# Four feed-forward blocks with attention and stick-breaking mixers on 512 tokens

A Trainium2 kernel in raw Bass, and a series of changes to it. Each change is traced through the code, then its result is given.

The kernel keeps the activations in `X` and streams 359 weight units through four `raw` slots. SP loads a unit, the Scalar engine rounds it into `w_hi` and adds to `hi_done`, and GpSimd writes the remainder `w_lo` and adds to `lo_done`. TensorE multiplies with the high and low parts and adds to `unit_done` for each finished unit; the Vector and Scalar engines then scale, activate, split and update the results. In the stick-breaking mixer, `stick_scores`, `cumulate` and `weigh` handle one head after another while units of the output projection are worked in between. Engines are ordered only by semaphore counts, where count u + 1 on `hi_done`, `lo_done` or `unit_done` stands for unit u.

## The inputs

The reference program's inputs, by name, type and shape:

~~~text
x: float32 [1, 512, 1024]
n1_g: float32 [1, 1024]
ffn1_w_in: float32 [1, 1024, 5632]
ffn1_w_out: float32 [1, 2816, 1024]
n2_g: float32 [1, 1024]
w_in: float32 [1, 1024, 4936]
rel_bias: float32 [1, 8, 257]
w_branch_a: float32 [1, 512, 1024]
w_branch_b: float32 [1, 512, 1024]
w_out: float32 [1, 1024, 1024]
n3_g: float32 [1, 1024]
ffn2_w_in: float32 [1, 1024, 5632]
ffn2_w_out: float32 [1, 2816, 1024]
nf_g: float32 [1024]
l0_ff1_norm_2: float32 [1024]
l0_ff1_w_in_2: float32 [1024, 5632]
l0_ff1_w_out_2: float32 [2816, 1024]
l0_mix_norm_2: float32 [1024]
l0_sb_w_qkv_2: float32 [1024, 3072]
l0_sb_q_norm_2: float32 [64]
l0_sb_k_norm_2: float32 [64]
l0_sb_w_o_2: float32 [1024, 1024]
l0_ff2_norm_2: float32 [1024]
l0_ff2_w_in_2: float32 [1024, 5632]
l0_ff2_w_out_2: float32 [2816, 1024]
l1_ff1_norm_2: float32 [1024]
l1_ff1_w_in_2: float32 [1024, 5632]
l1_ff1_w_out_2: float32 [2816, 1024]
l1_mix_norm_2: float32 [1024]
l1_lru_w_in_2: float32 [1024, 2048]
l1_lru_conv_w_2: float32 [4, 1024]
l1_lru_conv_b_2: float32 [1024]
l1_lru_w_r_2: float32 [16, 64, 64]
l1_lru_b_r_2: float32 [1024]
l1_lru_w_i_2: float32 [16, 64, 64]
l1_lru_b_i_2: float32 [1024]
l1_lru_lambda_2: float32 [1024]
l1_lru_w_o_2: float32 [1024, 1024]
l1_ff2_norm_2: float32 [1024]
l1_ff2_w_in_2: float32 [1024, 5632]
l1_ff2_w_out_2: float32 [2816, 1024]
~~~

## The kernel

This version passes the check below. Parts that the changes do not touch are left out, as marked.

~~~python
from contextlib import ExitStack
import numpy as np
import concourse.bass as bass
from concourse import mybir
F32, F32R, BF16 = mybir.dt.float32, mybir.dt.float32r, mybir.dt.bfloat16
ACT, ALU = mybir.ActivationFunctionType, mybir.AluOpType
P = 128
TOK = 512
D = 1024
DT = D // P
FT = 2816 // P
QT = TOK // P
HD = 64
HEADS = 8
SB_HEADS = 16
CHUNK = 64
TOPK = min(256, TOK // 4)
EPS = 1e-6
NSLOT = 4
AHEAD = 2
UK = 8
DOWN = [(0, 8), (8, 16), (16, FT)]
UP_UNITS, DOWN_UNITS = 2 * FT, len(DOWN) * DT
PROJ_UNITS, GATE_UNITS, QKV_UNITS, OUT_UNITS = 23, 3 * DT, 3 * DT, DT
FFN_UNITS = UP_UNITS + DOWN_UNITS
U_FFN1 = 0
U_PROJ = U_FFN1 + FFN_UNITS
U_GATE = U_PROJ + PROJ_UNITS
U_OUT = U_GATE + GATE_UNITS
U_FFN2 = U_OUT + OUT_UNITS
U_FFN3 = U_FFN2 + FFN_UNITS
U_QKV = U_FFN3 + FFN_UNITS
U_SBO = U_QKV + QKV_UNITS
U_FFN4 = U_SBO + OUT_UNITS
UNITS = U_FFN4 + FFN_UNITS
FFN_BASE = [U_FFN1, U_FFN2, U_FFN3, U_FFN4]
FFN_RES, MIX_RES = [0, 2, 3, 5], [1, 4]
S_START, S_FFN1, S_MIX1, S_FINAL, S_FFN3, S_MIX2 = range(6)
T_START, T_FFN1, T_MIX1, T_FINAL, T_FFN3, T_MIX2 = range(6)
G_FINAL = 6
FFN_STAT = [S_START, S_MIX1, S_FINAL, S_MIX2]
FFN_INPUT = [T_START, T_MIX1, T_FINAL, T_MIX2]
KI, QI, KB, VB, QB, QA, KA, VA = range(8)
PROJ = [(KI, 0)] + [(QI, t) for t in range(4)] + [(what, t) for t in range(4) for what in (QA, KA, VA)] + [
    (KB, 0), (VB, 0), (QB, 0), (QB, 1), (QB, 2), (QB, 3)]
PROJ_ALONE = 8
ROPE = [n for n, (what, _) in enumerate(PROJ) if what in (KI, QI, KB, QB)]
VALUES = [n for n, (what, _) in enumerate(PROJ) if what in (VA, VB)]
QUERY = (QI, QB, QA)
STORED = {KI: 0, QI: 1, QA: 5, KA: 9, VA: 13, KB: 17, VB: 18, QB: 19}
AGAIN = (U_GATE + NSLOT - 1) // NSLOT * NSLOT
QUARTER = HD // 8
PARTNER = [*range(QUARTER, 2 * QUARTER), *range(QUARTER), *range(2 * QUARTER, 32)]
INDEX = [(t, i) for t in range(4) for i in range(1, QT)]
INDEX_AT = [(2, 7), (3, 2), (3, 6), (4, 2), (4, 6), (5, 2), (5, 5), (6, 1), (6, 4), (6, 7), (7, 2), (7, 5)]
ROUNDS = TOPK // 8
TOP_EACH = 2
STEPS = [(0, i, c) for c in range(4) for i in range(QT)] + [(1, i, c) for i in range(QT) for c in range(4)]
HALF = len(STEPS) // 2
HEADS_OF = [[(2 * c, 2 * c + 1) for c in range(4)], [(c, 4 + (c ^ 1)) for c in range(4)]]
GROUPS = 2 * QT
LAST_STEP = len(STEPS) + 1
BETWEEN = len(PROJ) - PROJ_ALONE + 2 * DT
# ... lines 64 to 70 left out
STARTS = [next(t for t in range(2 * LAST_STEP + 2) if filled(t) > UK * n) for n in range(BETWEEN)]
ENDS = [next(t for t in range(2 * LAST_STEP + 2) if filled(t) >= UK * (n + 1)) for n in range(BETWEEN)]
def turned_in(m):
    first = [PROJ_ALONE - 1] if m == 0 else []
    return first + [PROJ_ALONE + n for n in range(len(PROJ) - PROJ_ALONE)
                    if (ENDS[n] + 2) // 2 == m and PROJ_ALONE + n in VALUES]
FAR = -1e30
OUTSIDE = -3.0e38
TAKEN = -3.2e38
TAKEN_BELOW = -3.1e38
def program(nc, weights, consts, consts_b, ropes, rel, gain_cols, head_gains, x, out):
    with ExitStack() as ctx:
        build(nc, ctx, weights, consts, consts_b, ropes, rel, gain_cols, head_gains, x, out)
def build(nc, ctx, weights, consts, consts_b, ropes, rel, gain_cols, head_gains, x, out):
    size = {F32: 4, F32R: 4, BF16: 2}
    fixed = [(nc.sbuf_base + 63) // 64 * 64]
    def place(name, shape, dt=F32, where=fixed):
        tensor = nc.alloc_sbuf_tensor_at(name, shape, dt, offset=where[0])
        where[0] += (int(np.prod(shape[1:])) * size[dt] + 31) // 32 * 32
        assert where[0] <= nc.sbuf_usable_end
        return tensor
# ... lines 92 to 102 left out
    X = place("x_sb", [P, DT, TOK])
# ... lines 104 to 113 left out
    mean_head_r, minus_upto_r, minus_ones_r = (const_r[:, n, :] for n in range(3))
    region = (fixed[0] + 511) // 512 * 512
    at = [region]
    h_hi = place("h_hi", [P, FT, TOK], F32R, at)
    h_lo = place("h_lo", [P, FT, TOK], F32R, at)
    scratch = place("scratch", [P, 7, TOK], F32, at)
    at = [region]
    first_squares = place("first_squares", [P, DT, TOK], F32, at)
    to_round = place("to_round", [P, 3, P], F32, at)
    at = [region]
    qa = place("qa", [P, 2, TOK], F32, at)
    ka = place("ka", [P, 2, TOK], F32, at)
    va = place("va", [P, 2, QT, P], F32, at)
    bias = place("bias", [P, HEADS, TOK], F32, at)
    rope = place("rope", [P, 2, TOK], F32, at)
    qb = place("qb", [P, 4, TOK], F32, at)
    kb = place("kb", [P, TOK], F32, at)
    vb = place("vb", [P, QT, P], F32, at)
    mask = [place(f"mask{i}", [P, P * (i + 1)], F32, at) for i in range(QT)]
# ... lines 133 to 148 left out
    def gate(j):
        return gates[:, (j + 12) % 16, :]
    width = [TOK - P * j for j in range(QT)]
    col = [0, width[0], width[0] + width[1] + width[3], width[0] + width[1]]
    SBW = sum(width)
# ... lines 154 to 160 left out
    sp = [place(f"sp_{part}", [P, SBW], F32R, at) for part in ("hi", "lo")]
    sb_w = [place(f"sb_w_{part}", [P, SBW], F32R, at) for part in ("hi", "lo")]
    qk_sq = [[place(f"q_sq_{part}", [P, TOK], F32R, at) for part in ("hi", "lo")]]
    assert at[0] <= region + 2 * FT * TOK * 4
    at = [region + 2 * FT * TOK * 4 + 2 * TOK * 4]
    qk_sq += [[place(f"k_sq_{part}", [P, TOK], F32R, at) for part in ("hi", "lo")]]
    PS = ctx.enter_context(nc.psum_tensor("ps", [P, 8, TOK], F32))
    ps_flat = PS[:, :, :].rearrange("p b n -> p (b n)")
    names = """hi_done lo_done unit_done consts_in to_round_in gains_in head_gains_in rope_in bias_in cols_ready
        x_updated x_normed sq_done ssq_zeroed ssq_done ms_done rms_done rstd_ready
        sq2_done ssq2_zeroed ssq2_done ms2_done r1_made m2_scaled rms2_done r2_made
        xn_hi_done xn_lo_done gate_scaled silu_done up_scaled h_made h_hi_done h_lo_done
        tables_scaled plain_made rope_sined rope_cosed rope_turned rope_added
        wi_made ki_twice wt_turned wt_copied v_made v_turned v_copied
        idx_done relu_done idx_added score_ready top_found top_taken mask_ready bias_ready
        s_done s_biased p_made inv_made p_normed p_turned pt_copied pv_done o_hi_done
        o_lo_done gate_in gate_sig branch_gated merged m_hi_done m_lo_done
        qk_made qk_sq_done qk_sq_hi qk_sq_split qk_ms qk_ln qk_inv qk_normed qk_hi qk_split sv_made sv_turned sv_hi sv_split so_main
        z_done abs_done e_done l_done sp_done sp_hi_done sp_split cum_done
        w_done w_hi_done w_split sb_pv so_hi_done so_lo_done stored""".split()
    S = {name: ctx.enter_context(nc.semaphore(name)) for name in names}
    raw_landed = [ctx.enter_context(nc.semaphore(f"raw_landed{s}")) for s in range(NSLOT)]
    x_landed = [ctx.enter_context(nc.semaphore(f"x_landed{k}")) for k in range(DT)]
    def evacuated_1(n):
        what, t = PROJ[n]
        if n in ROPE:
            return S["rope_cosed"], ROPE.index(n) + 1
        if n in VALUES:
            return S["v_made"], VALUES.index(n) + 1
        return S["plain_made"], 2 * t + 1 + (what == KA)
    def evacuated_between(n):
        if n < len(PROJ) - PROJ_ALONE:
            return evacuated_1(PROJ_ALONE + n)
        return S["gate_in"], n + PROJ_ALONE - len(PROJ) + 1
    def unit_between(n):
        return U_PROJ + PROJ_ALONE + n
    def evacuated_2(n):
        t, c = divmod(n, 3)
        return (S["sv_made"], t + 1) if c == 2 else (S["qk_made"], 2 * t + c + 1)
    block = ctx.enter_context(nc.Block())
    @block.sync
    def _(sp):
        def load(u, s):
            sp.dma_start(raw[s][:, :, :], weights[u]).then_inc(raw_landed[s], 16)
        def load_next(turn, s):
            sp.wait_ge(S["lo_done"], NSLOT * turn + (s + 1 - NSLOT))
            load(NSLOT * turn + s, s)
        load(0, 0)
        sp.dma_start(gains[:, :, :], gain_cols).then_inc(S["gains_in"], 16)
        for k in range(DT):
            sp.dma_start(X[:, k, :], x[:, k, :]).then_inc(x_landed[k], 16)
            if k == 5:
                load(1, 1)
        load(2, 2)
        sp.dma_start(const[:, :, :], consts[:, 0:2]).then_inc(S["consts_in"], 16)
        sp.dma_start(to_round[:, :, :], consts[:, 3:6]).then_inc(S["to_round_in"], 16)
        sp.dma_start(const_b[:, :, :], consts_b).then_inc(S["consts_in"], 16)
        load(3, 3)
        sp.dma_start(head_gain[:, 0:2], head_gains).then_inc(S["head_gains_in"], 16)
        with sp.Fori(1, U_PROJ // NSLOT) as it:
            for s in range(NSLOT):
                load_next(it, s)
        for n, (what, t) in enumerate(PROJ):
            sp.wait_ge(S["lo_done"], U_PROJ + n + 1 - NSLOT)
            s = (U_PROJ + n) % NSLOT
            sp.dma_start(raw[s][:, :, :], weights[U_PROJ + STORED[what] + t]).then_inc(raw_landed[s], 16)
        for u in range(U_GATE, AGAIN):
            sp.wait_ge(S["lo_done"], u + 1 - NSLOT)
            load(u, u % NSLOT)
        with sp.Fori(AGAIN // NSLOT, UNITS // NSLOT) as it:
# ... lines 231 to 234 left out
        for n in range(DT):
            sp.wait_ge(S["x_updated"], DT * FFN_RES[3] + n + 1)
            sp.dma_start(out[:, n, :], X[:, n, :]).then_inc(S["stored"], 16)
        sp.wait_ge(S["stored"], 16 * DT)
    @block.gpsimd
    def _(pool):
        def rest(turn, s):
            pool.wait_ge(S["hi_done"], NSLOT * turn + (s + 1))
            nc.gpsimd.tensor_tensor(w_lo[s][:, :, :], raw[s][:, :, :], w_hi[s][:, :, :].bitcast(F32),
                                    ALU.subtract).then_inc(S["lo_done"], 1)
        with pool.Fori(0, UNITS // NSLOT) as it:
            for s in range(NSLOT):
                rest(it, s)
        for s in range(UNITS % NSLOT):
            rest(UNITS // NSLOT, s)
    @block.tensor
    def _(pe):
        def unit(u, s, outs, tiles, before=None, start=True, stop=True, part=None):
            k0, k1 = part or (0, len(tiles))
            if k0 == 0:
                pe.wait_ge(S["lo_done"], u + 1)
            for k in range(k0, k1):
                hi, lo = tiles[k]
                if before:
                    before(k)
                opens = start and (k == 0 or outs[k] != outs[k - 1])
                ends = stop and (k == len(tiles) - 1 or outs[k] != outs[k + 1])
                to = PS[:, outs[k], :]
                pe.matmul(to, w_hi[s][:, k, :], hi, start=opens, stop=False)
                pe.matmul(to, w_hi[s][:, k, :], lo, start=False, stop=False)
                last = pe.matmul(to, w_lo[s][:, k, :], hi, start=False, stop=ends)
            if k1 == len(tiles):
                last.then_inc(S["unit_done"], 1)
        xn = [(xn_hi[:, k, :], xn_lo[:, k, :]) for k in range(DT)]
        def mean_square(stat):
            pe.wait_ge(S["ssq_done"], DT * (stat + 1))
            pe.matmul(PS[:, mean_bank(stat), :], mean_all, ssq[:, :], start=True, stop=True)\
              .then_inc(S["ms_done"], 1)
        def first_unit_waits(t, stat):
            def before(k):
                if k == DT - 1 and stat != S_START:
                    mean_square(stat)
                    if stat == S_FINAL:
                        pe.wait_ge(S["ssq2_done"], DT)
                        pe.matmul(PS[:, 5, :], mean_all, scratch[:, 0, :], start=True, stop=True)\
                          .then_inc(S["ms2_done"], 1)
                pe.wait_ge(S["xn_lo_done"], DT * t + k + 1)
            return before
        def bank_left(residuals, bank):
            pe.wait_ge(S["x_updated"], DT * (residuals - 1) + DT - 3 + bank)
        def ffn_up(n):
            def tile(F, j, before=None):
                u = FFN_BASE[n] + 2 * F
                for g in range(2):
                    if n and isinstance(F, int):
                        bank_left(FFN_RES[n], 2 * j + g)
                    unit(u + g, (FFN_BASE[n] + 2 * j + g) % NSLOT, [2 * j + g] * UK, xn, before if g == 0 else None)
            def first_mean(k):
                if k == 1:
                    pe.wait_ge(S["consts_in"], 32)
                    mean_square(S_START)
            tile(0, 0, first_unit_waits(FFN_INPUT[n], FFN_STAT[n]))
            tile(1, 1, first_mean if n == 0 else None)
            with pe.Fori(1, FT // 2) as it:
                for j in range(2):
                    pe.wait_ge(S["h_made"], 2 * it + (FT * n + j - 1))
                    tile(2 * it + j, j)
        def residual(u0, kinds, tiles, ready, freed, freed0):
            def body(it):
                for j in range(4):
                    pe.wait_ge(freed, 4 * it + (freed0 + j - 3))
                    for c, (k0, k1) in enumerate(kinds):
                        n_u = 4 * len(kinds)
# ... lines 308 to 313 left out
        def ffn_down(n):
            def ready(k):
                if k == 0:
                    pe.wait_ge(S["h_lo_done"], FT * n + FT - 1)
                if k == FT - 1:
                    pe.wait_ge(S["h_lo_done"], FT * n + FT)
            pe.wait_ge(S["h_made"], FT * n + FT - 1)
            freed, freed0 = (S["x_updated"], DT * FFN_RES[n]) if n else (S["ssq_done"], DT * S_FFN1)
            residual(FFN_BASE[n] + UP_UNITS, DOWN,
                     [(h_hi[:, k, :], h_lo[:, k, :]) for k in range(FT)], ready, freed, freed0)
        def index_scores(p):
# ... lines 325 to 330 left out
            for a in range(2):
                rows = slice(HD * a, HD * a + HD)
                pe.matmul(PS[:, 4 + a, 0:P * (i + 1)], qi[rows, t, P * i:P * (i + 1)],
                          ki[rows, 0:P * (i + 1)], start=True, stop=True).then_inc(S["idx_done"], 1)
        def projection_1():
            for n in range(PROJ_ALONE):
                if n < 4:
                    bank_left(FFN_RES[0] + 1, n)
                if n >= 4:
                    pe.wait_ge(*evacuated_1(n - 4))
                u = U_PROJ + n
                for k in range(UK):
                    unit(u, u % NSLOT, [n % 4] * UK, xn, first_unit_waits(T_FFN1, S_FFN1) if n == 0 else None,
                         part=(k, k + 1))
                    if (n, k) == (2, 0):
                        pe.wait_ge(S["wi_made"], 1)
                        for i in range(QT):
                            last = pe.transpose(PS[:, 6, 8 * i:8 * i + 8],
                                                scratch[HD:HD + HEADS, 6, P * i:P * (i + 1)],
                                                ident[HD:HD + HEADS, HD:HD + HEADS])
                        last.then_inc(S["wt_turned"], 1)
                    if (n, k) in INDEX_AT:
                        index_scores(INDEX_AT.index((n, k)))
        def turn_values_1(n):
            v = VALUES.index(n)
            pe.wait_ge(S["v_made"], v + 1)
            for i in range(QT):
                last = pe.transpose(PS[:, 7, P * i:P * (i + 1)], v_flat[:, P * i:P * (i + 1)], ident)
            last.then_inc(S["v_turned"], 1)
        def between(t):
            for g in range(filled(t - 1), filled(t)):
# ... lines 362 to 368 left out
        def scores(m):
# ... lines 370 to 377 left out
            for a in range(2):
                rows = slice(HD * a, HD * a + HD)
                t = c % 2 if br == 0 else HEADS_OF[1][c][a] % 4
                pe.matmul(PS[:, 4 + a, 0:P * (i + 1)], q[rows, t, P * i:P * (i + 1)],
                          k[rows, 0:P * (i + 1)], start=True, stop=True).then_inc(S["s_done"], 1)
        def turn_weights(n):
            br, i, c = STEPS[n]
# ... lines 385 to 392 left out
        def weigh_values(n):
# ... lines 394 to 400 left out
            for j in range(i + 1):
                for a in range(2):
# ... lines 403 to 406 left out
                    last = pe.matmul(PS[to, group % 2, at:at + P], v, p_t[:, a, P * j:P * (j + 1)],
                                     start=(j == 0), stop=(j == i))
            last.then_inc(S["pv_done"], 1)
        def attention_1():
            pe.wait_ge(S["relu_done"], 2 * len(INDEX))
# ... lines 412 to 428 left out
            def last_group(k):
                if k == 4:
                    pe.wait_ge(S["o_lo_done"], GROUPS)
# ... lines 432 to 437 left out
        def mixer_out_1():
            pe.wait_ge(S["gate_in"], 2 * DT)
            pe.wait_ge(S["merged"], DT - 1)
            residual(U_OUT, [(0, DT)], [(m_hi[:, k, :], m_lo[:, k, :]) for k in range(DT)],
                     lambda k: pe.wait_ge(S["m_lo_done"], k + 1), S["x_updated"], DT * MIX_RES[0])
        def project(k0, k1):
            for g in range(k0, k1):
# ... lines 445 to 447 left out
                unit(U_QKV + n, (U_QKV + n) % NSLOT, [4 + n % 2] * UK, xn,
                     first_unit_waits(T_FFN3, S_FFN3) if n == 0 else None, part=(k, k + 1))
        def head_mean_square(t, c):
            pe.wait_ge(S["qk_sq_split"], 2 * t + c + 1)
            if t == 0 and c == 0:
                pe.wait_ge(S["rms_done"], S_FFN3 + 1)
            if t and c == 0:
                pe.wait_ge(S["sv_split"], 2 * t)
# ... lines 456 to 460 left out
        def turn_values(t):
            pe.wait_ge(S["sv_made"], t + 1)
            pe.wait_ge(S["qk_ln"], 2 * t + 1)
            for i in range(QT):
                last = pe.transpose(PS[:, 6, P * i:P * (i + 1)], scratch[:, 6, P * i:P * (i + 1)], ident)
            last.then_inc(S["sv_turned"], 1)
        def three(out, a, b, start):
            pe.matmul(out, a[0], b[0], start=start, stop=False, skip_group_check=True)
            pe.matmul(out, a[0], b[1], start=False, stop=False, skip_group_check=True)
            return pe.matmul(out, a[1], b[0], start=False, stop=True, skip_group_check=True)
        def stick_scores(h):
            r, b = HD * (h % 2), h // 2 % 2
            pe.wait_ge(S["qk_split"], 2 * (h // 2) + 2)
            if h == 0:
                pe.wait_ge(S["x_updated"], DT * (FFN_RES[2] + 1))
            else:
                pe.wait_ge(S["w_done"], h)
# ... lines 478 to 480 left out
                      [q[r:r + HD, b, P * j:TOK] for q in sb_q], j < 3)
            for j in (0, 2):
                pe.matmul(ps_flat[:, col[j]:col[j] + P], ident_b, far_b,
                          start=False, stop=True, skip_group_check=True)
            apart = col[3] - col[1]
            two = ps_flat[:, col[1]:col[1] + 2 * apart].rearrange("p (b n) -> p b n", n=apart)[:, :, 0:P]
            pe.matmul(two, ident_b, far_b.unsqueeze(1).broadcast_to([P, 2, P]),
                      start=False, stop=True, skip_group_check=True).then_inc(S["z_done"], 1)
        def cumulate(h):
            for part, ready in ((sp[0], S["sp_hi_done"]), (sp[1], S["sp_split"])):
                pe.wait_ge(ready, h + 1)
                for j in range(QT):
                    for k in range(j, QT):
                        to = col[j] + P * (k - j)
                        last = pe.matmul(ps_flat[:, to:to + width[k]], (minus_upto_r if k == j else minus_ones_r),
                                         part[:, col[k]:col[k] + width[k]],
                                         start=False, stop=True, skip_group_check=True)
            last.then_inc(S["cum_done"], 1)
        def weigh(h):
            pe.wait_ge(S["w_split"], h + 1)
            pe.wait_ge(S["sv_split"], h + 1)
            if h:
                pe.wait_ge(S["so_lo_done"], h)
            for j in range(QT):
                for part in sb_w:
                    last = pe.matmul(PS[:, 3, P * j:TOK], sb_v[:, h // 2 % 2, h % 2, j, :],
                                     part[:, col[j]:col[j] + width[j]], start=(j == 0 and part is sb_w[0]),
                                     stop=True, skip_group_check=True)
            last.then_inc(S["sb_pv"], 1)
        so = [(so_hi[:, k, :], so_lo[:, k, :]) for k in range(DT)]
        def out_part(n, k0, k1):
            unit(U_SBO + n, (U_SBO + n) % NSLOT, [(n + 4) % 8] * DT, so,
                 lambda k: pe.wait_ge(S["so_lo_done"], 2 * k + 2), part=(k0, k1))
        def mixer_2():
            pairs = SB_HEADS // 2
# ... lines 516 to 520 left out
            for h in range(SB_HEADS):
# ... lines 522 to 525 left out
                if not odd:
# ... lines 527 to 531 left out
                    else:
                        pe.wait_ge(*evacuated_2(3 * pairs - 1))
                        out_part(1, 0, pairs - 2)
                        out_part(3, 0, 4)
# ... lines 536 to 540 left out
                else:
                    pe.wait_ge(S["sv_split"], 2 * pairs)
                    out_part(2, 0, pairs - 2)
                    out_part(0, pairs - 2, pairs - 1)
# ... lines 545 to 555 left out
                elif more:
                    out_part(0, 4, pairs - 2)
            for n in range(1, 4):
                out_part(n, pairs - 2, pairs - 1)
            weigh(SB_HEADS - 1)
            for n in range(4):
                out_part(n, pairs - 1, pairs)
            for n in range(4, DT):
                out_part(n, 0, DT)
        ffn_up(0)
        ffn_down(0)
        projection_1()
        attention_1()
        merge()
        mixer_out_1()
        ffn_up(1)
        ffn_down(1)
        ffn_up(2)
        ffn_down(2)
# ... lines 575 to 578 left out
    def _(act):
        def copy(dst, src):
            return nc.scalar.activation(dst, src, ACT.Copy)
        def round_weights(u, s, turn):
            act.wait_ge(raw_landed[s], 16 * turn + 16)
            if not (isinstance(u, int) and u < NSLOT):
                act.wait_ge(S["unit_done"], u + (1 - NSLOT))
            copy(w_hi[s][:, :, :], raw[s][:, :, :]).then_inc(S["hi_done"], 1)
        def ahead(u):
            if u + AHEAD < UNITS:
                round_weights(u + AHEAD, (u + AHEAD) % NSLOT, (u + AHEAD) // NSLOT)
        def ahead_in_loop(it, per, u0, j):
            v = u0 + j + AHEAD
            round_weights(per * it + v, v % NSLOT, (per // NSLOT) * it + v // NSLOT)
        def root_mean_square(stat):
            act.wait_ge(S["ms_done"], stat + 1)
            nc.scalar.activation(scratch[:, 6, :], PS[:, mean_bank(stat), :], ACT.Sqrt, bias=eps_col[:, 0:1])\
              .then_inc(S["rms_done"], 1)
            if stat == S_FINAL:
                act.wait_ge(S["m2_scaled"], 1)
                nc.scalar.activation(scratch[:, 5, :], scratch[:, 4, :], ACT.Sqrt, bias=eps_col[:, 0:1])\
                  .then_inc(S["rms2_done"], 1)
        def first_square(k):
            nc.scalar.activation(first_squares[:, k, :], X[:, k, :], ACT.Square).then_inc(S["sq_done"], 1)
        def square(k, b, stat, n_before):
            if not isinstance(n_before, int) or n_before >= 2:
                act.wait_ge(S["ssq_done"], n_before + (DT * stat - 1))
            nc.scalar.activation(scratch[:, 4 + b, :], X[:, k, :], ACT.Square).then_inc(S["sq_done"], 1)
            if stat == S_FINAL:
                act.wait_ge(S["ssq2_done"], n_before)
                nc.scalar.activation(scratch[:, 1, :], X[:, k, :], ACT.Square,
                                     scale=gains[:, G_FINAL, bass.ds(k, 1)]).then_inc(S["sq2_done"], 1)
        def round_input(k, t):
            nc.scalar.activation(xn_hi[:, k, :], X[:, k, :], ACT.Copy, scale=gains[:, t, bass.ds(k, 1)])\
              .then_inc(S["xn_hi_done"], 1)
        def ffn_up(n):
            def tile(F, j, first=False):
                u = FFN_BASE[n] + 2 * F if isinstance(F, int) else None
                if first:
                    ahead(u)
                    if n == 0:
                        ahead(u + 1)
                    root_mean_square(FFN_STAT[n])
                    if n:
                        ahead(u + 1)
                elif u is not None:
                    ahead(u)
                    ahead(u + 1)
                f = FT * n + F if isinstance(F, int) else F + FT * n
                act.wait_ge(S["gate_scaled"], f + 1)
                nc.scalar.activation(scratch[:, j, :], scratch[:, j, :], ACT.Silu).then_inc(S["silu_done"], 1)
                act.wait_ge(S["h_made"], f + 1)
                copy(h_hi[:, F, :], scratch[:, 2 + j, :]).then_inc(S["h_hi_done"], 1)
            tile(0, 0, first=True)
            tile(1, 1)
            with act.Fori(1, FT // 2) as it:
                for j in range(2):
                    ahead_in_loop(it, 4, FFN_BASE[n], 2 * j)
                    ahead_in_loop(it, 4, FFN_BASE[n], 2 * j + 1)
                    tile(2 * it + j, j)
        def residual(u0, per, r, t, stat):
            with act.Fori(0, 2) as it:
                for j in range(4):
                    for c in range(per):
                        ahead_in_loop(it, 4 * per, u0, j * per + c)
                    tail(4 * it + j, j % 2, r, t, stat)
        def tail(k, b, r, t, stat):
            act.wait_ge(S["x_updated"], k + (DT * r + 1))
            square(k, b, stat, k)
            round_input(k, t)
        def projection_1():
            act.wait_ge(S["unit_done"], U_PROJ)
            act.dma_start(rope[:, :, :], ropes).then_inc(S["rope_in"], 16)
            runs = bass.AP(rel.tensor, 1, [[1, P], [rel.shape[1], HEADS], [1, TOK]])
            act.dma_start(bias[:, :, :], runs).then_inc(S["bias_in"], 16)
            for n in range(PROJ_ALONE):
                ahead(U_PROJ + n)
                if n == 0:
                    root_mean_square(S_FFN1)
                if n == 1:
                    act.wait_ge(S["rope_added"], 1)
                    act.dma_start(ki[HD:P, :], ki[0:HD, :]).then_inc(S["ki_twice"], 16)
                for p in index_in(n):
                    t, i = INDEX[p]
                    if p >= 2:
                        act.wait_ge(S["idx_added"], 2 * p - 2)
                    for a in range(2):
                        act.wait_ge(S["idx_done"], 2 * p + a + 1)
                        nc.scalar.activation(scratch[:, 2 * (p % 2) + a, 0:P * (i + 1)],
                                             PS[:, 4 + a, 0:P * (i + 1)], ACT.Relu).then_inc(S["relu_done"], 1)
        def copy_values(n):
# ... lines 670 to 673 left out
            dst = vb[:, :, :] if v == 4 else va[:, v % 2, :, :]
            copy(dst, PS[:, 7, :].rearrange("p (i n) -> p i n", i=QT)).then_inc(S["v_copied"], 1)
        def round_group(g):
            act.wait_ge(S["pv_done"], 4 * g + 4)
# ... lines 678 to 683 left out
        def attention_1():
            for m in range(LAST_STEP + 1):
# ... lines 686 to 690 left out
                if m < len(STEPS):
                    W = P * (STEPS[m][1] + 1)
# ... lines 693 to 698 left out
                if 1 <= m <= len(STEPS):
                    W = P * (STEPS[m - 1][1] + 1)
# ... lines 701 to 708 left out
            def sigmoids(n):
                for j in (2 * n, 2 * n + 1):
                    act.wait_ge(S["gate_in"], j + 1)
                    nc.scalar.activation(gate(j), gate(j), ACT.Sigmoid).then_inc(S["gate_sig"], 1)
# ... lines 713 to 719 left out
        def mixer_2():
# ... lines 721 to 742 left out
            def round_out(h):
                r = HD * (h % 2)
                act.wait_ge(S["sb_pv"], h + 1)
                copy(so_hi[r:r + HD, h // 2, :], PS[r:r + HD, 3, :]).then_inc(S["so_hi_done"], 1)
# ... lines 747 to 756 left out
            for h in range(SB_HEADS):
# ... lines 758 to 760 left out
                if h:
                    act.wait_ge(S["w_split"], h)
                nc.scalar.activation(sb_e[:, :], ps_flat[:, 0:SBW], ACT.Abs).then_inc(S["abs_done"], 1)
                act.wait_ge(S["abs_done"], h + 1)
                nc.scalar.activation(sb_e[:, :], sb_e[:, :], ACT.Exp, scale=-1.0).then_inc(S["e_done"], 1)
# ... lines 766 to 777 left out
                act.wait_ge(S["cum_done"], h + 1)
                nc.scalar.activation(sb_e[:, :], ps_flat[:, 0:SBW], ACT.Exp).then_inc(S["w_done"], 1)
                if not odd and more:
                    head_rms(t + 1, 0)
                for n in rounded_behind(h):
                    ahead(U_QKV + n - AHEAD)
            round_out(SB_HEADS - 1)
            for k in range(DT):
                if k + 2 < DT:
                    ahead(U_SBO + k + 2)
                tail(k, k % 2, MIX_RES[1], T_MIX2, S_MIX2)
        round_weights(0, 0, 0)
        for k in range(DT):
            act.wait_ge(x_landed[k], 16)
            if k == 0:
                act.wait_ge(S["gains_in"], 16)
            round_input(k, T_START)
            if k == 5:
                round_weights(1, 1, 0)
        for k in range(DT):
            first_square(k)
        act.wait_ge(S["cols_ready"], 2)
        ffn_up(0)
        residual(FFN_BASE[0] + UP_UNITS, len(DOWN), FFN_RES[0], T_FFN1, S_FFN1)
        projection_1()
        attention_1()
        merge()
        residual(U_OUT, 1, MIX_RES[0], T_MIX1, S_MIX1)
        ffn_up(1)
        residual(FFN_BASE[1] + UP_UNITS, len(DOWN), FFN_RES[1], T_FINAL, S_FINAL)
# ... lines 808 to 814 left out
    def _(dve):
        def multiply(dst, p, q):
            return nc.vector.tensor_tensor(dst, p, q, ALU.mult)
        def scale_two(dst, p, scalar, q):
            return nc.vector.scalar_tensor_tensor(dst, p, scalar, q, ALU.mult, ALU.mult)
        def reciprocal_rms(stat):
            dve.wait_ge(S["rms_done"], stat + 1)
            nc.vector.reciprocal(rstd[:, :], scratch[:, 6, :]).then_inc(S["rstd_ready"], 1)
            dve.wait_ge(S["rstd_ready"], stat + 1)
        def zero_ssq(stat):
            nc.vector.memset(ssq[:, :], 0.0).then_inc(S["ssq_zeroed"], 1)
            dve.wait_ge(S["ssq_zeroed"], stat + 1)
        def tail(k, b, t, stat):
            add_square(k, scratch[:, 4 + b, :], stat)
            split_input(k, t)
        def add_square(k, squares, stat):
            dve.wait_ge(S["sq_done"], k + (DT * stat + 1))
            if not (isinstance(k, int) and k + stat == 0):
                dve.wait_ge(S["ssq_done"], k + DT * stat)
            nc.vector.tensor_tensor(ssq[:, :], ssq[:, :], squares, ALU.add).then_inc(S["ssq_done"], 1)
            if stat == S_FINAL:
                dve.wait_ge(S["sq2_done"], k + 1)
                nc.vector.tensor_tensor(scratch[:, 0, :], scratch[:, 0, :], scratch[:, 1, :], ALU.add)\
                    .then_inc(S["ssq2_done"], 1)
        def split_input(k, t):
            dve.wait_ge(S["xn_hi_done"], k + (DT * t + 1))
            nc.vector.scalar_tensor_tensor(xn_lo[:, k, :], X[:, k, :], gains[:, t, bass.ds(k, 1)],
                                           xn_hi[:, k, :].bitcast(F32), ALU.mult, ALU.subtract)\
                .then_inc(S["xn_lo_done"], 1)
        def ffn_up(n):
            def tile(F, j):
                u, f = 2 * F + FFN_BASE[n], F + FT * n
                dve.wait_ge(S["unit_done"], u + 1)
                multiply(scratch[:, j, :], PS[:, 2 * j, :], rstd[:, :]).then_inc(S["gate_scaled"], 1)
                dve.wait_ge(S["unit_done"], u + 2)
                multiply(scratch[:, 2 + j, :], PS[:, 2 * j + 1, :], rstd[:, :]).then_inc(S["up_scaled"], 1)
                dve.wait_ge(S["silu_done"], f + 1)
                dve.wait_ge(S["up_scaled"], f + 1)
                multiply(scratch[:, 2 + j, :], scratch[:, 2 + j, :], scratch[:, j, :]).then_inc(S["h_made"], 1)
                dve.wait_ge(S["h_hi_done"], f + 1)
                nc.vector.tensor_tensor(h_lo[:, F, :], scratch[:, 2 + j, :], h_hi[:, F, :].bitcast(F32),
                                        ALU.subtract).then_inc(S["h_lo_done"], 1)
            if n == 2:
                final_norms()
            else:
                reciprocal_rms(FFN_STAT[n])
            for j in range(2):
                tile(j, j)
            if n == 2:
                for k in range(DT):
                    scale_two(X[:, k, :], X[:, k, :], gains[:, G_FINAL, k:k + 1], scratch[:, 6, :])\
                        .then_inc(S["x_normed"], 1)
                dve.wait_ge(S["x_normed"], DT)
            with dve.Fori(1, FT // 2) as it:
                for j in range(2):
                    tile(2 * it + j, j)
        def final_norms():
            dve.wait_ge(S["rms_done"], S_FINAL + 1)
            nc.vector.reciprocal(scratch[:, 6, :], scratch[:, 6, :]).then_inc(S["r1_made"], 1)
            dve.wait_ge(S["r1_made"], 1)
# ... lines 875 to 880 left out
            dve.wait_ge(S["r2_made"], 1)
            multiply(rstd[:, :], scratch[:, 5, :], scratch[:, 6, :]).then_inc(S["rstd_ready"], 1)
            dve.wait_ge(S["rstd_ready"], S_FINAL + 1)
        def residual(u0, per, factor, r, t, stat):
            if stat is not None:
# ... lines 886 to 892 left out
        def update(k, bank, units, factor, r, t, stat, b):
            dve.wait_ge(S["unit_done"], units)
            nc.vector.scalar_tensor_tensor(X[:, k, :], PS[:, bank, :], factor, X[:, k, :],
                                           ALU.mult, ALU.add).then_inc(S["x_updated"], 1)
            if stat is not None:
                dve.wait_ge(S["x_updated"], k + (DT * r + 1))
                tail(k, b, t, stat)
        def evacuate(dst, bank, factor):
            if factor == 1.0:
                return multiply(dst, PS[:, bank, :], rstd[:, :])
            return scale_two(dst, PS[:, bank, :], factor, rstd[:, :])
# ... lines 904 to 940 left out
        def projection_1():
            reciprocal_rms(S_FFN1)
            nc.vector.memset(mask[0][:, :], 0.0).then_inc(S["mask_ready"], 1)
            dve.wait_ge(S["rope_in"], 16)
            for n in range(2):
                multiply(rope[:, n, :], rope[:, n, :], rstd[:, :]).then_inc(S["tables_scaled"], 1)
            dve.wait_ge(S["mask_ready"], 1)
            nc.vector.memset(mask[0][0:CHUNK, CHUNK:P], FAR).then_inc(S["mask_ready"], 1)
            dve.wait_ge(S["bias_in"], 16)
            nc.vector.memset(bias[0:CHUNK, :, 0:CHUNK], FAR).then_inc(S["bias_ready"], 1)
            for n in range(PROJ_ALONE):
                if n:
                    evacuate_1(n - 1)
                if n == 2:
                    dve.wait_ge(S["wt_turned"], 1)
                    nc.vector.tensor_copy(w_tok, PS[:, 6, 0:32]).then_inc(S["wt_copied"], 1)
                for p in index_in(n):
                    add_index(p)
            evacuate_1(PROJ_ALONE - 1)
        def add_index(p):
            t, i = INDEX[p]
            W = P * (i + 1)
# ... lines 963 to 999 left out
        def add_bias(m):
            br, i, c = STEPS[m]
            W = P * (i + 1)
# ... lines 1003 to 1014 left out
        def normalise(m):
            W = P * (STEPS[m][1] + 1)
# ... lines 1017 to 1068 left out
        def mixer_2():
# ... lines 1070 to 1079 left out
            def split_squares(t, c):
                dve.wait_ge(S["qk_sq_hi"], 2 * t + c + 1)
                nc.vector.tensor_tensor(qk_sq[c][1][:, :], scratch[:, 4 + c, :], qk_sq[c][0][:, :].bitcast(F32),
                                        ALU.subtract).then_inc(S["qk_sq_split"], 1)
            def head_norm(t, c):
                dve.wait_ge(S["qk_inv"], 2 * t + c + 1)
# ... lines 1086 to 1091 left out
                dve.wait_ge(S["qk_hi"], 2 * t + c + 1)
                nc.vector.tensor_tensor(lo, full, hi.bitcast(F32), ALU.subtract).then_inc(S["qk_split"], 1)
            def split_values(t):
                dve.wait_ge(S["sv_hi"], 2 * t + 2)
# ... lines 1096 to 1101 left out
            def split_out(h):
# ... lines 1103 to 1106 left out
                nc.vector.tensor_tensor(lo, PS[r:r + HD, 3, :], so_hi[r:r + HD, h // 2, :].bitcast(F32),
                                        ALU.subtract).then_inc(S["so_main"], 1)
                dve.wait_ge(S["so_main"], h + 1)
                nc.vector.tensor_tensor(lo, PS[other:other + HD, 3, :], lo.bitcast(F32), ALU.add)\
                    .then_inc(S["so_lo_done"], 1)
            reciprocal_rms(S_FFN3)
            dve.wait_ge(S["cols_ready"], 3)
            make(0, 0)
            make(0, 1)
# ... lines 1116 to 1121 left out
            for h in range(SB_HEADS):
# ... lines 1123 to 1130 left out
                if h:
                    dve.wait_ge(S["cum_done"], h)
                nc.vector.tensor_copy(sp[0][:, :], sb_e[:, :]).then_inc(S["sp_hi_done"], 1)
                dve.wait_ge(S["sp_hi_done"], h + 1)
                nc.vector.tensor_tensor(sp[1][:, :], sb_e[:, :], sp[0][:, :].bitcast(F32), ALU.subtract)\
                    .then_inc(S["sp_split"], 1)
                if not odd:
                    split_values(t)
# ... lines 1139 to 1154 left out
                if h:
                    split_out(h - 1)
            split_out(SB_HEADS - 1)
            for k in range(4):
                update(k, (k + 4) % 8, U_SBO + k + 1, 1.0, MIX_RES[1], T_MIX2, None, k % 2)
            for k in range(4):
                tail(k, k % 2, T_MIX2, S_MIX2)
            for k in range(4, DT):
                update(k, (k + 4) % 8, U_SBO + k + 1, 1.0, MIX_RES[1], T_MIX2, S_MIX2, k % 2)
        nc.vector.memset(eps_col[:, :], EPS).then_inc(S["cols_ready"], 1)
        nc.vector.memset(one_col[:, :], 1.0).then_inc(S["cols_ready"], 1)
        zero_ssq(S_START)
        dve.wait_ge(S["gains_in"], 16)
        for k in range(DT):
            split_input(k, T_START)
        for k in range(DT):
            add_square(k, first_squares[:, k, :], S_START)
        dve.wait_ge(S["to_round_in"], 16)
        nc.vector.tensor_copy(const_r[:, :, :], to_round[:, :, :])
        dve.wait_ge(S["head_gains_in"], 16)
        nc.vector.tensor_scalar(head_gain[:, 2:3], head_gain[:, 0:1], HD ** -0.5, None, ALU.mult)
        multiply(gains[:, T_FINAL, :], gains[:, T_FINAL, :], gains[:, G_FINAL, :])
        nc.vector.tensor_copy(head_gain[:, 3:4], head_gain[:, 1:2]).then_inc(S["cols_ready"], 1)
        ffn_up(0)
        residual(FFN_BASE[0] + UP_UNITS, len(DOWN), 0.5, FFN_RES[0], T_FFN1, S_FFN1)
        projection_1()
        attention_1()
# ... lines 1182 to 1190 left out
def mean_bank(stat):
    return 7 if stat == S_FFN3 else 4
# ... lines 1193 to 1200 left out
def index_in(n):
    return [p for p, (unit, _) in enumerate(INDEX_AT) if unit == n]
def _units(w, width=P):
    k, n = w.shape
    return w.reshape(k // P, P, n // P, P).transpose(2, 1, 0, 3)
def _ffn_units(w_in, w_out):
    up = _units(w_in).reshape(2, FT, P, UK, P).transpose(1, 0, 2, 3, 4).reshape(UP_UNITS, P, UK, P)
    down = np.pad(_units(w_out), ((0, 0), (0, 0), (0, len(DOWN) * UK - FT), (0, 0)))
    down = down.reshape(DT, P, len(DOWN), UK, P).transpose(0, 2, 1, 3, 4).reshape(DOWN_UNITS, P, UK, P)
    return [up, down]
# ... lines 1211 to 1238 left out
def kernel(**inputs):
# ... lines 1240 to 1267 left out
    args = [nc.dram_tensor(name, v.shape, mybir.dt.from_np(v.dtype), kind="ExternalInput").ap()
            for name, v in arrays.items()]
    args.append(nc.dram_tensor("out_t", (P, DT, TOK), F32, kind="ExternalOutput").ap())
# ... lines 1271 to 1275 left out
~~~

## The check

Each version is built for the chip and then run in the instruction-level simulator with its race detector on. The run must end, and the outputs must be finite and agree with the reference within bounds. A version can fail by a data race (a PSUM bank conflict among them), a semaphore race, a deadlock, NaN or inf, wrong values, a read of memory that it has not written, or a refusal by the build. The simulator fills memory that was never written with NaN and refuses most reads of bytes that still belong to an earlier tile.

## Change 1, to the kernel above

~~~diff
--- before.py
+++ after.py
@@ -622,7 +622,8 @@
                     if n:
                         ahead(u + 1)
                 elif u is not None:
-                    ahead(u)
+                    if u > 2:
+                        ahead(u)
                     ahead(u + 1)
                 f = FT * n + F if isinstance(F, int) else F + FT * n
                 act.wait_ge(S["gate_scaled"], f + 1)
~~~

In the Scalar engine's `ffn_up`, the change puts the first `ahead(u)` of an unrolled, non-first `tile` under the condition `u > 2`, leaving `ahead(u + 1)` as it was. Two things are to be checked: whether `round_weights` is still issued exactly once for every unit, and whether each `hi_done` count that `rest` waits for stands for the `w_hi` slot that it then reads.

`round_weights` adds one to `hi_done` per call. Units 0 and 1 are rounded before `ffn_up(0)`, and `tile(0, 0, first=True)` rounds 2 and 3. `tile(1, 1)` has `u` = 2, so the skipped `ahead(u)` was the rounding of unit 4; `ahead(u + 1)` rounds 5 and the loop starts at 6. The other bases give 125, 193 and 293, so unit 4 alone is lost.

The fifth count now comes from unit 5, in slot 1, while `rest` reads `w_hi[0]`, still unit 0's. That wrong operand is a value fault and blocks no engine. From there, each count comes one unit late.

In `mixer_2`, `out_part(3, 0, 4)` opens unit 283 + 3 = 286, so PE needs `lo_done` 287 and `rest` needs `hi_done` 287. Units 0 to 286 without unit 4 give 286. Unit 287 is rounded by `ahead(U_SBO + k + 2)`, behind `round_out(SB_HEADS - 1)`, which needs `sb_pv` 16. `weigh(SB_HEADS - 1)` supplies that, behind the blocked PE, so the count cannot come, even if the Scalar engine stops sooner at an earlier head's `round_out`: a deadlock.

Verdict: it deadlocks.

Result: the version deadlocked.

~~~text
DeadlockException: Deadlock detected!
simulate(): machine quiescent with 8 timeline(s) still parked — deadlock:
  Core 0: PL waits for ACT, ACT waits for PE, PE waits for PL.
  The program has branches, so an instruction said to be still to come may never run.
  Core 0: PL is stuck at I-319 (TensorTensor, kernel.py:243): hi_done (Sem100) is 286 and must be >= 287. ACT I-8468 (Activation, kernel.py:581) would add 1, but comes 10 instructions after I-8450, where ACT is stuck; 35 more instructions would add to it.
  Core 0: ACT is stuck at I-8450 (Activation, kernel.py:581): sb_pv (Sem197) is 13 and must be >= 14. PE I-5618 (Matmult, kernel.py:506) would add 1, but comes 21 instructions after I-5592, where PE is stuck; 2 more instructions would add to it.
[cut]
~~~

## Change 2, to the kernel above

~~~diff
--- before.py
+++ after.py
@@ -487,14 +487,16 @@
             pe.matmul(two, ident_b, far_b.unsqueeze(1).broadcast_to([P, 2, P]),
                       start=False, stop=True, skip_group_check=True).then_inc(S["z_done"], 1)
         def cumulate(h):
-            for part, ready in ((sp[0], S["sp_hi_done"]), (sp[1], S["sp_split"])):
+            within = [(j, j) for j in range(QT)]
+            across = [(j, k) for j in range(QT) for k in range(j + 1, QT)]
+            for part, ready, pairs in ((sp[0], S["sp_hi_done"], within + across),
+                                       (sp[1], S["sp_split"], across + within)):
                 pe.wait_ge(ready, h + 1)
-                for j in range(QT):
-                    for k in range(j, QT):
-                        to = col[j] + P * (k - j)
-                        last = pe.matmul(ps_flat[:, to:to + width[k]], (minus_upto_r if k == j else minus_ones_r),
-                                         part[:, col[k]:col[k] + width[k]],
-                                         start=False, stop=True, skip_group_check=True)
+                for j, k in pairs:
+                    to = col[j] + P * (k - j)
+                    last = pe.matmul(ps_flat[:, to:to + width[k]], (minus_upto_r if k == j else minus_ones_r),
+                                     part[:, col[k]:col[k] + width[k]],
+                                     start=False, stop=True, skip_group_check=True)
             last.then_inc(S["cum_done"], 1)
         def weigh(h):
             pe.wait_ge(S["w_split"], h + 1)
~~~

The change reorders the matmuls in `cumulate`, so that `sp[0]` takes the `j == k` pairs first and `sp[1]` takes them last. Two things are to be checked: whether each pair still adds once per part into columns of `ps_flat` whose accumulation is already open, and whether the matmul that increments `cum_done` is the last to read `sp` and write those columns.

`within` holds the 4 pairs with `j == k` and `across` the 6 with `k > j`, so either concatenation holds all ten. Each part still makes ten matmuls with the same `to`, stationary matrix and slice of `part`. A pair covers `width[k]` columns ending at `col[j] + width[j]`, inside columns that the score matmuls wrote earlier on the same queue. All twenty pass `start=False`: none clears a `has_written` bit, each adds, and the new order changes only fp32 rounding. `pe.wait_ge(ready, h + 1)` still precedes each part's first read.

The second list ends with `within`, so `last` is pair (3, 3) on `sp[1]`. The Trainium skill, "TensorE: Matmul & The Clock Gate", states that matmuls start and complete in program order, so `cum_done` follows the other nineteen. That count releases the Scalar engine's `Exp` of `ps_flat[:, 0:SBW]` and, through `dve.wait_ge(S["cum_done"], h)`, the next overwrite of `sp[0]`. Both come after every sum is complete and `sp` is no longer read.

Verdict: it passes the check.

Result: the version passed the check.

## Change 3, on top of change 2

~~~diff
--- before.py
+++ after.py
@@ -290,7 +290,7 @@
                         bank_left(FFN_RES[n], 2 * j + g)
                     unit(u + g, (FFN_BASE[n] + 2 * j + g) % NSLOT, [2 * j + g] * UK, xn, before if g == 0 else None)
             def first_mean(k):
-                if k == 1:
+                if k == 4:
                     pe.wait_ge(S["consts_in"], 32)
                     mean_square(S_START)
             tile(0, 0, first_unit_waits(FFN_INPUT[n], FFN_STAT[n]))
~~~

The change moves the `consts_in` wait and `mean_square(S_START)` in `first_mean` from before tile 1 of the unit to before tile 4. Two things are to be checked: whether everything that must happen before `ms_done` can happen without it, and whether the `mean_all` matmul into bank 4 leaves the open accumulation in bank 2 untouched.

PE reaches `ms_done` after `consts_in` 32 and, in `mean_square`, `ssq_done` 8. SP issues both `consts_in` loads before its first wait. The eight sums use `first_square` results that the Scalar engine issues before its `ffn_up(0)`. Unit 2, which now carries the mean at its tile 4, needs `lo_done` 3; the first tile's `ahead(u)` rounds unit 2 before `root_mean_square` waits for `ms_done`. Tiles 1 to 3 need nothing more: `unit` waited for `lo_done` at `k0 == 0`, and unit 0 waited for all eight `xn_lo_done` counts. Nothing ahead of the mean depends on it.

Unit 2 has `j` = 1 and `g` = 0, so it accumulates in bank 2. `opens` is true at tile 0 only, and tiles 4 to 7 add. `mean_bank(S_START)` is 4. The Trainium skill, "PSUM — Partial Sum Buffer", limits the clearing by a starting matmul to the bank of its output, so bank 2 keeps its bits and its partial sum. The tiles of `ffn_up` use banks 0 to 3, which leaves bank 4 to the mean.

Verdict: it passes the check.

Result: the version passed the check.
